# A change to a kernel

A Trainium2 kernel in Tile. Each change is traced through the code before it is run; then its result is given, and at the end why.

## The inputs

From the reference program:

~~~python
D_MODEL = 2048
BATCH = 1
SEQ = 256
DEPTH = 1
SB_HEADS = 16
SB_HEAD_DIM = 128
SB_BLOCK = 128
GDN_HEADS = 16
GDN_K_DIM = 128
GDN_V_DIM = 128
GDN_CONV = 4
GDN_CHUNK = 64
D_FF = -(-8 * D_MODEL // (3 * 256)) * 256
EPS = 1e-6
D_SB = SB_HEADS * SB_HEAD_DIM
D_GDN_K = GDN_HEADS * GDN_K_DIM
D_GDN_V = GDN_HEADS * GDN_V_DIM
D_GDN_QKV = 2 * D_GDN_K + D_GDN_V
IN_SPLITS = (D_SB, D_SB, D_SB, D_GDN_QKV, D_GDN_V, GDN_HEADS, GDN_HEADS, D_MODEL, D_MODEL)
IN_OFFSETS = tuple(int(o) for o in np.cumsum(IN_SPLITS)[:-1])
D_IN = int(sum(IN_SPLITS))
kernel_name = 'hybrid_stickbreak_gdn_adaln_block'
_drawn_inputs = setup_inputs
def setup_inputs(seed: int = 0) -> dict:
    key = jax.random.key(seed)
    ks = jax.random.split(key, 20)
    f32 = jnp.float32
    nrm = lambda k, shape, s: jax.random.normal(k, shape, f32) * s
    gain = lambda k, shape: 1.0 + 0.02 * jax.random.normal(k, shape, f32)
    dt = jnp.exp(jax.random.uniform(ks[10], (DEPTH, GDN_HEADS), f32, np.log(1e-3), np.log(1e-1)))
    return {
        'x': nrm(ks[0], (BATCH, SEQ, D_MODEL), 1.0),
        'c': nrm(ks[1], (BATCH, D_MODEL), 1.0),
        'w_mod': nrm(ks[2], (DEPTH, D_MODEL, 6 * D_MODEL), 0.5 * D_MODEL ** -0.5),
        'b_mod': nrm(ks[3], (DEPTH, 6 * D_MODEL), 0.02),
        'norm1_w': gain(ks[4], (DEPTH, D_MODEL)),
        'w_in': nrm(ks[5], (DEPTH, D_MODEL, D_IN), D_MODEL ** -0.5),
        'q_norm_w': gain(ks[6], (DEPTH, SB_HEAD_DIM)),
        'k_norm_w': gain(ks[7], (DEPTH, SB_HEAD_DIM)),
        'conv_w': nrm(ks[8], (DEPTH, GDN_CONV, D_GDN_QKV), GDN_CONV ** -0.5),
        'a_log': jnp.log(jax.random.uniform(ks[9], (DEPTH, GDN_HEADS), f32, 1.0, 16.0)),
        'dt_bias': dt + jnp.log(-jnp.expm1(-dt)),
        'o_norm_w': gain(ks[11], (DEPTH, GDN_V_DIM)),
        'p_a': nrm(ks[12], (DEPTH, D_SB, D_MODEL), D_SB ** -0.5),
        'p_b': nrm(ks[13], (DEPTH, D_GDN_V, D_MODEL), D_GDN_V ** -0.5),
        'w_out': nrm(ks[14], (DEPTH, D_MODEL, D_MODEL), D_MODEL ** -0.5),
        'norm2_w': gain(ks[15], (DEPTH, D_MODEL)),
        'w_gate': nrm(ks[16], (DEPTH, D_MODEL, D_FF), D_MODEL ** -0.5),
        'w_up': nrm(ks[17], (DEPTH, D_MODEL, D_FF), D_MODEL ** -0.5),
        'w_down': nrm(ks[18], (DEPTH, D_FF, D_MODEL), D_FF ** -0.5),
    }
def setup_inputs(seed=0):
    import zlib
    import numpy as np
    out = dict(_drawn_inputs(seed))
    spreads = {}
    factors = {'b_mod': 2.701,
     'norm1_w': 8.0,
     'q_norm_w': 22.054,
     'k_norm_w': 21.933,
     'a_log': 2.87,
     'o_norm_w': 8.0,
     'norm2_w': 8.0}
    for name, (base, spread) in spreads.items():
        noise = np.random.default_rng([zlib.crc32(name.encode()), seed]).standard_normal(out[name].shape)
        drawn = base * np.exp(spread * noise) if base else spread * noise
        out[name] = __import__('jax').numpy.asarray(drawn.astype(out[name].dtype))
    for name, factor in factors.items():
        out[name] = (out[name] * factor).astype(out[name].dtype)
    return out
~~~

## The kernel

This version passes the check below. Parts that the changes do not touch are left out, as marked.

~~~python
from collections import deque
from contextlib import ExitStack
import numpy as np
import concourse.bass as bass
import concourse.tile as tile
from concourse import mybir
F32 = mybir.dt.float32
F32R = mybir.dt.float32r
AF = mybir.ActivationFunctionType
ALU = mybir.AluOpType
AX = mybir.AxisListType
PSUM = bass.MemoryType.PSUM
P = 128
D = 2048
T = 256
NB = T // P
KT = D // P
H = 16
HG = 4
NG = H // HG
# ... lines 21 to 30 stand in the diff
OFF_GQ, OFF_GK, OFF_GV = 6144, 8192, 10240
OFF_Z, OFF_BA, OFF_GA, OFF_GB = 12288, 14336, 14368, 16416
def shape_constants():
    r = np.arange(P)[:, None]
    c = np.arange(P)[None, :]
    q = np.arange(64)[None, :]
    cols = [
        (r == c),
        np.ones((P, P)),
        (r <= c),
        (r > c),
# ... lines 42 to 48 stand in the diff
class Job:
    def __init__(self, w, c0, act, done, kt=KT, chan=False, pump=2, hooks=None, before=None, tag="acc", kb=0):
        self.w, self.c0, self.act, self.done = w, c0, act, done
        self.kt, self.chan, self.pump = kt, chan, pump
        self.hooks = hooks or {}
        self.before = before
        self.tag, self.kb = tag, kb
def body(tc, cst, x, c, w_mod, b_mod, norm1_w, w_in, q_norm_w, k_norm_w, conv_w, a_log, dt_bias,
# ... lines 57 to 59 left out
    x, w_mod, b_mod, w_in, p_a, p_b, w_out, w_gate, w_up, w_down, out, conv_w = (
        t[0] for t in (x, w_mod, b_mod, w_in, p_a, p_b, w_out, w_gate, w_up, w_down, out, conv_w))
    xv = x.rearrange("(b p) d -> p b d", p=P)
    cp = ctx.enter_context(tc.tile_pool(name="cp", bufs=1))
    wp = ctx.enter_context(tc.tile_pool(name="wp", bufs=1))
    big = ctx.enter_context(tc.tile_pool(name="big", bufs=6))
    ps = ctx.enter_context(tc.tile_pool(name="ps", bufs=4, space=PSUM))
    def bank(name, tag="ms"):
        return ps.tile([P, 512], F32, tag=tag, name=name)
    def s16(name, dt=F32):
        return big.tile([P, 16, T], dt, tag="s16", name=name)
    def mm(o, lhsT, rhs, start=True, stop=True):
        nc.tensor.matmul(o, lhsT=lhsT, rhs=rhs, start=start, stop=stop, skip_group_check=True)
    def tt(o, a, b, op):
        nc.vector.tensor_tensor(out=o, in0=a, in1=b, op=op)
    def stt(o, a, s, b, op0, op1, **kw):
        nc.vector.scalar_tensor_tensor(out=o, in0=a, scalar=s, in1=b, op0=op0, op1=op1, **kw)
    def act(o, i, f, **kw):
        nc.scalar.activation(out=o, in_=i, func=f, **kw)
    def f32(t):
        return t.bitcast(F32)
    cs = cp.tile([P, 8 * P + 64 * len(LEVELS)], F32, name="cs")
    nc.sync.dma_start(out=cs, in_=cst)
    ident, ones, triU, triL, negtriL, negones, maskS, m1 = (cs[:, i * P:(i + 1) * P] for i in range(8))
    xmask = [cs[:, 8 * P + 64 * i:8 * P + 64 * (i + 1)] for i in range(len(LEVELS))]
    rmask = cp.tile([P, 4, P], F32R, name="rmask")
# ... lines 86 to 91 stand in the diff
    crow = cp.tile([96, 2, P], F32, name="crow")
    nc.gpsimd.memset(rows, 0.0)
    nc.sync.dma_start(out=rows[32:48], in_=c.rearrange("o (k p) -> (o k) p", p=P))
    nc.sync.dma_start(out=rows[0:16], in_=norm1_w.rearrange("o (k p) -> (o k) p", p=P))
# ... lines 96 to 101 left out
    pb = bank("pb_cols")
    tr(pb[:, 0:P], rows)
# ... lines 104 to 106 left out
    qkw = cp.tile([P, 2], F32, name="qkw")
    nc.vector.tensor_scalar(out=qkw[:, 0:1], in0=cols[:, 48:49], scalar1=ISD, scalar2=None, op0=ALU.mult)
    nc.vector.tensor_copy(out=qkw[:, 1:2], in_=cols[:, 49:50])
    half = cp.tile([P, 16], F32, name="half")
    nc.gpsimd.memset(half, -0.5)
    def rsqrt(o, i):
        nc.gpsimd.tensor_tensor(out=o, in0=i, in1=half[:, 0:o.shape[-1]], op=ALU.pow)
    def mod_steps(i, acc, tag, width, bufs):
        v0 = i * D
        nc.gpsimd.memset(acc, 0.0)
        nc.sync.dma_start(out=acc[0:1], in_=b_mod[v0:v0 + D].rearrange("(o d) -> o d", o=1))
        parts = [(k, j) for k in range(KT) for j in range(0, D, width)]
        tiles = {}
        def load(n):
            k, j = parts[n]
            t = wp.tile([P, width], F32, tag=tag, name=f"wm{i}_{n}", bufs=bufs)
# ... lines 123 to 125 left out
        for n, (k, j) in enumerate(parts):
            if n + 1 < len(parts):
                load(n + 1)
            t = tiles.pop(n)
            stt(acc[:, j:j + width], t, cc[:, k:k + 1], acc[:, j:j + width], ALU.mult, ALU.add)
            yield
    def mod_cols(acc, o):
        for j in range(2):
            b = bank("pb_mod")
            for i in range(8):
                k = 8 * j + i
                mm(b[:, i * 64:(i + 1) * 64], acc[:, k * P:(k + 1) * P], ones[:, 0:64])
            nc.vector.tensor_copy(out=o[:, 8 * j:8 * j + 8], in_=b[:, 0:512:64])
            yield
    def mod_bcast(acc, o, pool):
        for j in range(4):
            sl = slice(j * 512, (j + 1) * 512)
            hi = pool.tile([P, 512], F32R, tag="c2", name="bch", bufs=4)
            lo = pool.tile([P, 512], F32R, tag="c2", name="bcl", bufs=4)
            nc.scalar.copy(out=hi, in_=acc[:, sl])
            tt(lo, acc[:, sl], f32(hi), ALU.subtract)
            yield
            b = bank("pb_bc")
            mm(b, onesr, hi, True, False)
            mm(b, onesr, lo, False, True)
            nc.scalar.copy(out=o[:, sl], in_=b)
            yield
    chains = deque()
    tph = {}
    credit = [0.0]
    def pump(n):
        credit[0] = min(credit[0] + n, 3.0) if n < 100 else n
        n = int(credit[0])
        credit[0] -= n
        while n > 0 and chains:
            try:
                next(chains[0])
                n -= 1
            except StopIteration:
                chains.popleft()
    def drain():
        while chains:
            pump(1000)
    background = deque()
    def pump_bg(n=1):
        while n > 0 and background and "tp" in tph:
            try:
                next(background[0])
# ... lines 174 to 179 stand in the diff
        steps += [(j, q) for j in jobs for q in range(j.kt // 2)]
        ns = len(steps)
        raws, splits = {}, {}
        def load(n):
            j, q = steps[n]
            r = wp.tile([P, 2, 512], F32, tag="raw", name="raw", bufs=RAWS)
            nc.sync.dma_start(out=r, in_=j.w[j.kb * P + q * 256:j.kb * P + (q + 1) * 256, j.c0:j.c0 + 512].rearrange("(k p) n -> p k n", p=P))
            raws[n] = r
        def split(n):
            r = raws.pop(n)
            wh = wp.tile([P, 2, 512], F32R, tag="wh", name="wh", bufs=3)
            wl = wp.tile([P, 2, 512], F32R, tag="wl", name="wl", bufs=3)
            nc.scalar.copy(out=wh, in_=r)
            tt(wl, r, f32(wh), ALU.subtract)
# ... lines 194 to 206 stand in the diff
                j.acc = [bank("acc", j.tag) for _ in range(2)]
            wh, wl = splits.pop(n)
            acc = j.acc
            for kk in range(2):
                k = q * 2 + kk
                if k in j.hooks:
                    j.hooks[k]()
                ah, al = j.act()
                ka = j.kb + k
                first, last = k == 0, k == j.kt - 1
                if j.chan:
                    for cb in range(4):
                        o = acc[cb // 2][:, (cb % 2) * T:(cb % 2 + 1) * T]
                        s = slice(cb * P, (cb + 1) * P)
                        mm(o, wh[:, kk, s], ah[:, ka], first and cb % 2 == 0, False)
                        mm(o, wh[:, kk, s], al[:, ka], False, False)
                        mm(o, wl[:, kk, s], ah[:, ka], False, last)
                else:
                    for b in range(NB):
                        s = slice(b * P, (b + 1) * P)
                        mm(acc[b], ah[:, ka, s], wh[:, kk], first, False)
                        mm(acc[b], al[:, ka, s], wh[:, kk], False, False)
                        mm(acc[b], ah[:, ka, s], wl[:, kk], False, last)
                if n < n_outer and sums:
# ... lines 231 to 233 left out
                pump(j.pump)
# ... lines 235 to 237 left out
            if q == j.kt // 2 - 1:
                j.done(acc)
    tps_cm = tc.tile_pool(name="tps", bufs=1, reuse_waits="tile")
    tps = tps_cm.__enter__()
    acc01 = big.tile([P, 2, D], F32, tag="s16", name="acc01")
    accb = big.tile([P, 2, D], F32, tag="s16", name="accb")
    nc.gpsimd.memset(acc01, 0.0)
    nc.sync.dma_start(out=acc01[0:1, 0], in_=b_mod[D:2 * D].rearrange("(o d) -> o d", o=1))
# ... lines 246 to 248 left out
    def u_sums(pi):
        k0, kn = pieces[pi]
        c0, cn = k0 * P, kn * P
# ... lines 252 to 276 left out
    for _ in range(8):
        next(sums[0])
    xs = big.tile([P, NB, D], F32, tag="s16", name="xs")
# ... lines 280 to 302 left out
    for j in range(KT // 2):
        pt = bank("pb_u")
# ... lines 305 to 308 left out
        nc.scalar.copy(out=xT[:, 2 * j:2 * j + 2], in_=pt.rearrange("p (a t) -> p a t", t=T))
    wbah = tps.tile([P, KT, 32], F32R, name="wbah")
    wbal = tps.tile([P, KT, 32], F32R, name="wbal")
    nc.scalar.copy(out=wbah, in_=wba)
    tt(wbal, wba, f32(wbah), ALU.subtract)
    uh, ul = s16("uh", F32R), s16("ul", F32R)
    uact = lambda: (uh, ul)
    pba = []
    def u_piece(pi):
        k0, kn = pieces[pi]
        for _ in sums.pop():
# ... lines 320 to 336 left out
    beta = cp.tile([P, NB, H], F32, name="beta")
    gt = cp.tile([P, NB, H], F32, name="gt")
    gth = cp.tile([P, NB, H], F32R, name="gth")
    gtl = cp.tile([P, NB, H], F32R, name="gtl")
    egc = cp.tile([P, NB, H], F32, name="egc")
    edec = cp.tile([P, H], F32, name="edec")
    def gdn_scalars():
        baT = cp.tile([32, T], F32, name="baT")
        nc.vector.tensor_copy(out=baT, in_=pba[0][0:32, 0:T])
        pt = bank("pb_ba2")
# ... lines 347 to 353 left out
        act(gs[:, 0], ba[:, :, 0:16], AF.Exp, scale=-1.0)
        nc.vector.tensor_scalar(out=gs[:, 0], in0=gs[:, 0], scalar1=1.0, scalar2=None, op0=ALU.add)
        nc.vector.reciprocal(out=beta, in_=gs[:, 0])
        y = gs[:, 1]
        tt(y, ba[:, :, 16:32], adt[:, 1:2, :].to_broadcast([P, NB, H]), ALU.add)
        act(gs[:, 2], y, AF.Abs)
        act(gs[:, 2], gs[:, 2], AF.Exp, scale=-1.0)
        act(gs[:, 2], gs[:, 2], AF.Ln, bias=1.0)
        stt(gs[:, 3], y, 0.0, gs[:, 2], ALU.max, ALU.add)
        act(ea, adt[:, 0], AF.Exp)
        stt(gt, gs[:, 3], -1.0, ea.unsqueeze(1).to_broadcast([P, NB, H]), ALU.mult, ALU.mult)
        nc.scalar.copy(out=gth, in_=gt)
        tt(gtl, gt, f32(gth), ALU.subtract)
        pg = bank("pb_g")
        mm(pg[:, 0:32], triU, gt.rearrange("p a b -> p (a b)"))
        mm(pg[:, 32:48], triL, gt[:, 0])
        act(egc, pg[:, 0:32].rearrange("p (a b) -> p a b", b=H), AF.Exp)
        act(edec, pg[:, 32:48], AF.Exp)
    def bc(v, n=P):
        return v.unsqueeze(2).to_broadcast([P, v.shape[1], n])
    def mid(v, n):
        return v.unsqueeze(1).to_broadcast([P, n, v.shape[1]])
    def four(b):
        return b.rearrange("p (h n) -> p h n", h=4)
    def conv_done(dst, blk, part=None):
        def done(acc):
            if part is not None:
                for i in range(2):
                    tt(part[:, i], acc[i], part[:, i], ALU.add)
                acc = [part[:, i] for i in range(2)]
            for cb in range(4):
                ch = blk * 4 + cb
                src = acc[cb // 2][:, (cb % 2) * T:(cb % 2 + 1) * T]
                d = dst[:, cb]
                w = lambda tap: cwv[:, tap * 48 + ch:tap * 48 + ch + 1]
                act(d, src, AF.Copy, scale=w(3))
                for tap in (2, 1, 0):
                    s = 3 - tap
# ... lines 392 to 403 stand in the diff
        u0 = four(wB[:, 2, 512:1024])
        u0e = four(wB[:, 3, 0:512])
# ... lines 406 to 578 stand in the diff
        tph["tp"] = tph["cm"].__enter__()
        tph["obp"] = big.tile([P, NB, D], F32, tag="s16", name="obp")
        gdn_scalars()
    part = []
    def park(i):
        def done(acc):
            if not part:
                part.append(big.tile([P, 4, 2, 512], F32, tag="s16", name="part"))
            for n in range(2):
                nc.scalar.copy(out=part[0][:, i, n], in_=acc[n])
        return done
    jobs = []
    outer = ([], [])
    for g in range(NG):
        tl = {}
# ... lines 594 to 599 stand in the diff
            def done(acc, tl=tl, n=n, i=i, g=g, begin=begin):
                if g == 0 and n == "q":
                    open_phase()
# ... lines 603 to 609 stand in the diff
            piece_hook = lambda lo, hi: {k0: (lambda pi=pi: u_piece(pi)) for pi, (k0, _) in enumerate(pieces)
# ... lines 611 to 622 stand in the diff
            oa["h"], oa["l"] = s16("oah", F32R), s16("oal", F32R)
            tc.keep_in_program_order(nc.scalar.preload_act_table_set("natural_log_exp_and_others"))
        tp = tph["tp"]
# ... lines 626 to 654 stand in the diff
            mm(z[:, T:W3], kT[:, h, P:T], qT[:, h, P:T])
# ... lines 656 to 690 stand in the diff
            mm(po[:, P:T], vs[:, 1, hc], wt[:, T:W3], False, True)
# ... lines 692 to 701 stand in the diff
            def done(acc, tl=tl, n=n, g=g):
# ... lines 703 to 711 stand in the diff
        yield from mod_steps(i, acc, "mraw", 1024, 2)
        yield from mod_cols(acc, mcols[:, slot])
    background.append(mod_col_task(3, 3))
    background.append(mod_col_task(4, 2))
    st = {}
    def ga_begin():
        st["ga"] = big.tile([P, NB, D], F32, tag="s16", name="ga")
    def ga_done(n):
        def done(acc):
            for b in range(NB):
# ... lines 722 to 731 stand in the diff
    jobs = []
    def pa_done(n):
        def done(acc):
            for b in range(NB):
                d = st["ga"][:, b, n * 512:(n + 1) * 512]
                tt(d, acc[b], d, ALU.mult)
        return done
    for n in range(4):
        jobs.append(Job(p_a, n * 512, lambda: (oa["h"], oa["l"]), pa_done(n)))
    def split_out(o_h, o_l, pt, k0, b, scale=None):
        oh = o_h[:, k0:k0 + 4, b * P:(b + 1) * P]
        ol = o_l[:, k0:k0 + 4, b * P:(b + 1) * P]
        if scale is None:
            nc.scalar.copy(out=oh, in_=four(pt))
            tt(ol, four(pt), f32(oh), ALU.subtract)
        else:
            act(oh, four(pt), AF.Copy, scale=scale)
            stt(ol, four(pt), scale, f32(oh), ALU.mult, ALU.subtract)
    def transpose_chain(src, o_h, o_l, k0, scale=None):
        for b in range(NB):
            pt = bank("pb_tr")
            for i in range(4):
                tr(pt[:, i * P:(i + 1) * P], src(b)[:, i * P:(i + 1) * P])
            yield
            split_out(o_h, o_l, pt, k0, b, scale)
# ... lines 757 to 759 left out
    def z_done(n):
        def done(acc):
            for b in range(NB):
                zs = tq.tile([P, 512], F32, tag="c2", name="zs", bufs=4)
                act(zs, acc[b], AF.Silu)
                d = tph["obp"][:, b, n * 512:(n + 1) * 512]
                tt(d, d, zs, ALU.mult)
            chains.append(transpose_chain(lambda b: tph["obp"][:, b, n * 512:(n + 1) * 512], st["obh"], st["obl"], n * 4, onc))
        return done
# ... lines 769 to 772 left out
    def gb_done(n):
        def done(acc):
# ... lines 775 to 779 left out
    def pb_begin():
        drain()
        st["mh"], st["ml"] = s16("mh", F32R), s16("ml", F32R)
    def pb_done(n):
        def done(acc):
# ... lines 785 to 790 left out
    for n in range(4):
        jobs.append(Job(p_b, n * 512, lambda: (st["obh"], st["obl"]), pb_done(n), pump=1,
                        before=pb_begin if n == 0 else None))
    def gate_task(i, key):
        acc = tq.tile([P, D], F32, tag="macc2", name="macc2", bufs=1)
        yield from mod_steps(i, acc, "mraw", 1024, 2)
# ... lines 797 to 803 left out
    def wo_done(n):
        def done(acc):
            for b in range(NB):
                sl = slice(n * 512, (n + 1) * 512)
# ... lines 808 to 813 left out
    for n in range(4):
        jobs.append(Job(w_out, n * 512, lambda: (st["mh"], st["ml"]), wo_done(n), pump=1,
                        before=wo_begin if n == 0 else None, hooks={12: drain} if n == 0 else None))
# ... lines 817 to 824 left out
        hn = big.tile([P, NB, D], F32, tag="s16", name="hn")
# ... lines 826 to 832 left out
    def norm_apply(src, A, B, oh, ol):
        for j in range(KT // 2):
            pt = bank("pb_u")
# ... lines 836 to 850 left out
    for part, (f0, nf) in enumerate(((0, 6), (6, 5))):
# ... lines 852 to 854 left out
            fb = [big.tile([P, 4, 1024], F32R, tag="s16", name=f"ff{i}") for i in range(3)]
            st["fb"] = fb
        class FF:
# ... lines 858 to 862 left out
            def __getitem__(self, key):
                _, k, s = key
# ... lines 865 to 870 left out
        def g_done(f):
            def done(acc):
                st["sg"] = []
                for b in range(NB):
                    t = tq.tile([P, 512], F32, tag="sg", name="sg", bufs=4)
                    act(t, acc[b], AF.Silu)
                    st["sg"].append(t)
            return done
        def up_done(f):
            def done(acc):
# ... lines 881 to 884 left out
                chains.append(transpose_chain(lambda b: sg[b], fh, fl, f * 4))
            return done
        for f in range(nf):
            c0 = (f0 + f) * 512
            jobs.append(Job(w_gate, c0, u2act, g_done(f), pump=1, before=half_begin if f == 0 else None))
            jobs.append(Job(w_up, c0, u2act, up_done(f), pump=1))
# ... lines 891 to 893 left out
        def dn_done(n, part):
            def done(acc):
                sl = slice(n * 512, (n + 1) * 512)
                for b in range(NB):
                    t = tq.tile([P, 512], F32, tag="c2", name="dt", bufs=4)
                    tt(t, acc[b], st["g2"][:, sl], ALU.mult)
                    hd = st["h"][:, b, sl]
                    tt(hd, hd, t, ALU.add)
                    if part:
                        nc.sync.dma_start(out=out[b * P:(b + 1) * P, sl], in_=hd)
            return done
        for n in range(4):
            jobs.append(Job(w_down[f0 * 512:(f0 + nf) * 512], n * 512,
                            lambda: (FF(st["fb"], 0), FF(st["fb"], 1)), dn_done(n, part), kt=nf * 4, pump=1,
                            before=dn_begin if n == 0 else None, hooks={nf * 4 - 4: drain} if n == 0 else None))
# ... lines 909 to 914 stand in the diff
        'o_norm_w', 'p_a', 'p_b', 'w_out', 'norm2_w', 'w_gate', 'w_up', 'w_down']
def kernel(**inputs):
    import concourse.bacc as _bacc
    from concourse.bass_utils import run_bass_kernel_spmd as _run
# ... lines 919 to 921 left out
    for name, a in feed:
        arrays[f"in_{name}"] = a
        args.append(nc.dram_tensor(f"in_{name}", a.shape, mybir.dt.from_np(a.dtype), kind="ExternalInput").ap())
    o = nc.dram_tensor("out_0", (1, T, D), F32, kind="ExternalOutput").ap()
# ... lines 926 to 929 left out
~~~

## The check

Each version is built for the chip and then run in the instruction-level simulator with its race detector on. The run must end, and the outputs must be finite and agree with the reference within bounds. A version can fail by a data race, a semaphore race, a deadlock, NaN or inf, wrong values, a read of memory that it has not written, or a refusal by the build. The simulator fills memory that was never written with NaN and refuses most reads of bytes that still belong to an earlier tile. Tile gives a tile its slot at its first write; tiles of one tag take their slots in the order in which the code first writes them, while other ready work may be reordered; a deadlock over slots is found when the kernel is built.

## Change 1, to the kernel above

~~~diff
--- before.py
+++ after.py
@@ -21,10 +21,17 @@
 DFF = 5632
 EPS = 1e-6
 RAWS = 6
-PUMP_G = 1.5
-PUMP_G2 = 2.5
+PUMP_G2 = 1.4
+PUMP_GL = 1.1
+PUMP_S = 1.0
+PUMP_GA = 1.6
 BGF = 120
-PUMP_S = 2.0
+AHEAD = 2
+H2 = 5
+F_G = 1
+F_BV = 1
+ORD = 1
+ORD2 = 0
 LEVELS = (2, 4, 8, 16, 32)
 ISD = float(128 ** -0.5)
 OFF_SBQ, OFF_SBK, OFF_SBV = 0, 2048, 4096
@@ -42,7 +49,7 @@
         -1.0 * (r > c),
         -np.ones((P, P)),
         (r < c),
-        -1.0 * ((r % 2 == 1) & (c == r - 1)),
+        ((r % 2 == 1) & (c == r - 1)),
     ]
     cols += [((r // s) == 2 * (q // s)) for s in LEVELS]
     return np.ascontiguousarray(np.concatenate([np.asarray(m, np.float32) for m in cols], axis=1))
@@ -86,6 +93,7 @@
     for i, m in enumerate((triU, negtriL, negones, ones)):
         nc.scalar.copy(out=rmask[:, i], in_=m)
     triUr, negtriLr, negonesr, onesr = (rmask[:, i] for i in range(4))
+    xm = [m.bitcast(mybir.dt.uint32) for m in xmask]
     def tr(o, i):
         nc.tensor.transpose(o, i, ident)
     rows = cp.tile([P, P], F32, name="rows")
@@ -174,6 +182,15 @@
                 n -= 1
             except StopIteration:
                 background.popleft()
+    guard = []
+    def order():
+        if ORD:
+            g = tc.manual_schedule(engines={mybir.EngineType.PE})
+            g.__enter__()
+            guard.append(g)
+    def unorder():
+        while guard:
+            guard.pop().__exit__(None, None, None)
     def run_jobs(jobs, bg_every=0, outer=(), bg_from=0):
         steps = [(j, q) for group in outer for q in range(group[0].kt // 2) for j in group]
         n_outer = len(steps)
@@ -194,13 +211,16 @@
             splits[n] = (wh, wl)
         for n in range(min(RAWS - 1, ns)):
             load(n)
-        split(0)
+        for n in range(AHEAD):
+            split(n)
         tick = 0
         for n, (j, q) in enumerate(steps):
             if n + RAWS - 1 < ns:
                 load(n + RAWS - 1)
-            if n + 1 < ns:
-                split(n + 1)
+            if n == n_outer and (outer or ORD2):
+                order()
+            if n + AHEAD < ns:
+                split(n + AHEAD)
             if q == 0:
                 if j.before:
                     j.before()
@@ -392,12 +412,14 @@
                     stt(d[:, s:], src[:, :T - s], w(tap), d[:, s:], ALU.mult, ALU.add)
             act(dst, dst, AF.Silu)
         return done
+    GDN_ORDER = ("K0 D0 K1 KK0 D1 T0 V0 X0 KK1 Q0 T1 X0 V1 Q0 A0 X0 X1 Q0 Q1 B0 X0 X1 A1 Q0 Q1 B1 X0 X1 . Q0 Q1 . "
+                 "Y0 X1 . W0 Q1 . U0 X1 . S0 Q1 . S1 Y1 O0 . W1 R1 . U1 . . O1 . E1").split()
     def gdn_chain(g, qT, kT, vT):
         hs = slice(g * HG, (g + 1) * HG)
         wA, wB = (big.tile([P, 4, 1024], F32, tag="s16", name=f"gw{i}") for i in range(2))
         sysv = lambda t: t.rearrange("p (s n) -> p s n", n=P)
         bv, L, Dm, attT = (sysv(wA[:, i]) for i in range(4))
-        U, Tm, att = (sysv(wB[:, i]) for i in range(3))
+        U, Tm = (sysv(wB[:, i]) for i in range(2))
         tp = tph["tp"]
         obp = tph["obp"]
         X = wB[:, 2, 0:512].rearrange("p (s n) -> p s n", n=64)
@@ -406,173 +428,194 @@
         k0 = four(wB[:, 3, 512:1024])
         rr = tp.tile([P, 2, 16], F32, tag="rr", name="rr", bufs=2)
         r = rr[:, 1]
-        sqj = tp.tile([P, 512], F32, tag="h2", name="sqj", bufs=4)
-        for i, src in enumerate((kT, qT)):
-            for cch in range(NB):
-                ts = slice(cch * P, (cch + 1) * P)
-                b = bank("pb_k")
-                for h in range(HG):
-                    tr(b[:, h * P:(h + 1) * P], src[:, h, ts])
-                if i == 0 and cch == 0:
-                    nc.scalar.copy(out=k0, in_=four(b))
-                for h in range(HG):
-                    n = (1 - i) * 8 + cch * HG + h
-                    act(sqj[:, h * P:(h + 1) * P], b[:, h * P:(h + 1) * P], AF.Square, accum_out=rr[:, 0, n:n + 1])
-                yield
-            n8 = slice((1 - i) * 8, (1 - i) * 8 + 8)
-            nc.vector.tensor_scalar(out=rr[:, 0, n8], in0=rr[:, 0, n8], scalar1=EPS, scalar2=None, op0=ALU.add)
-            rsqrt(r[:, n8], rr[:, 0, n8])
-            yield
-            if i == 0:
-                rk = r[:, 8:16]
-                two = lambda v: v.rearrange("p (c h) -> p c h", c=NB)
-                co = tp.tile([P, 3, 8], F32, tag="co", name="co", bufs=2)
-                tt(two(co[:, 0]), beta[:, :, hs], two(rk), ALU.mult)
-                tt(co[:, 1], co[:, 0], rk, ALU.mult)
-                tt(co[:, 2, 0:4], co[:, 1, 4:8], egc[:, 1, hs], ALU.mult)
-                brk, brk2, bge = co[:, 0], co[:, 1], co[:, 2, 0:4]
-                yield
-        for cch in range(NB):
-            ts = slice(cch * P, (cch + 1) * P)
-            s4 = slice(cch * HG, (cch + 1) * HG)
-            b = bank("pb_v")
-            for h in range(HG):
-                tr(b[:, h * P:(h + 1) * P], vT[:, h, ts])
-            tt(bv[:, s4], four(b), bc(brk[:, s4]), ALU.mult)
-            yield
-            Gh, Gl = (four(tp.tile([P, 512], F32R, tag="h2", name=f"G{i}", bufs=4)) for i in range(2))
-            tt(Gh, mid(triL, HG), bc(f32(gth)[:, cch, hs]), ALU.mult)
-            tt(Gl, mid(triL, HG), bc(f32(gtl)[:, cch, hs]), ALU.mult)
-            yield
-            b = bank("pb_d")
-            mm(b, triUr, Gh, True, False)
-            mm(b, triUr, Gl, False, True)
-            act(Dm[:, s4], four(b), AF.Exp)
-            yield
-        for cch in range(NB):
-            ts = slice(cch * P, (cch + 1) * P)
-            s4 = slice(cch * HG, (cch + 1) * HG)
-            b = bank("pb_kk")
-            for h in range(HG):
-                s = cch * HG + h
-                mm(b[:, h * P:(h + 1) * P], kT[:, h, ts], kT[:, h, ts])
-            for h in range(HG):
-                s = cch * HG + h
-                stt(L[:, s], b[:, h * P:(h + 1) * P], brk2[:, s:s + 1], Dm[:, s], ALU.mult, ALU.mult)
-            yield
-            b = bank("pb_qk")
-            for h in range(HG):
-                mm(b[:, h * P:(h + 1) * P], qT[:, h, ts], kT[:, h, ts])
-            tt(att[:, s4], four(b), Dm[:, s4], ALU.mult)
-            yield
-            b = bank("pb_at")
-            for h in range(HG):
-                tr(b[:, h * P:(h + 1) * P], att[:, cch * HG + h])
-            tt(attT[:, s4], four(b), mid(triU, HG), ALU.mult)
-            yield
+        rq, rk = r[:, 0:8], r[:, 8:16]
+        co = tp.tile([P, 3, 8], F32, tag="co", name="co", bufs=2)
+        brk, nbrk2, bge = co[:, 0], co[:, 1], co[:, 2, 0:4]
+        sso = tp.tile([P, 4, 8], F32, tag="sso", name="sso", bufs=2)
         flat = lambda t: t.rearrange("p s n -> p (s n)")
-        tt(Tm, L, mid(m1, 8), ALU.mult)
-        yield
-        tt(Tm, Tm, mid(ident, 8), ALU.add)
-        yield
-        nc.vector.transpose(out=flat(U), in_=flat(Tm))
-        yield
-        for li, s in enumerate(LEVELS):
-            odd = U.rearrange("p y (b t s) -> p y b t s", t=2, s=s)[:, :, :, 1, :]
-            b = bank("pb_x")
-            for y_ in range(8):
-                mm(b[:, y_ * 64:(y_ + 1) * 64].rearrange("p (b s) -> p b s", s=s), L[:, y_], odd[:, y_])
-                if y_ == 3:
-                    yield
-            tt(X, b.rearrange("p (y n) -> p y n", n=64), mid(xmask[li], 8), ALU.mult)
-            yield
-            b = bank("pb_q")
-            for y_ in range(8):
-                mm(b[:, y_ * 64:(y_ + 1) * 64], Tm[:, y_], X[:, y_])
-                if y_ == 3:
-                    yield
-            tt(odd, odd, b.rearrange("p (y b s) -> p y b s", y=8, s=s), ALU.subtract)
-            yield
-            if s < 32:
-                nc.vector.transpose(out=flat(Tm), in_=flat(U))
-                yield
+        h2 = lambda n, dt=F32: four(tp.tile([P, 512], dt, tag="h2", name=n, bufs=H2))
+        level = [0, 0]
         H64 = slice(0, 64)
         L64 = slice(64, 128)
-        b = bank("pb_t")
-        for y_ in range(8):
-            nc.tensor.transpose(b[H64, y_ * 64:(y_ + 1) * 64], U[H64, y_, H64], ident[H64, H64])
-        nc.scalar.copy(out=Tm[H64, :, H64], in_=b[H64].rearrange("p (y n) -> p y n", n=64))
+        hold = {}
+        def gates(c):
+            Gh, Gl = h2("Gh", F32R), h2("Gl", F32R)
+            for h in range(HG):
+                hh = g * HG + h
+                if F_G:
+                    act(Gh[:, h], triL, AF.Copy, scale=f32(gth)[:, c, hh:hh + 1])
+                    act(Gl[:, h], triL, AF.Copy, scale=f32(gtl)[:, c, hh:hh + 1])
+            if not F_G:
+                tt(Gh, mid(triL, HG), bc(f32(gth)[:, c, hs]), ALU.mult)
+                tt(Gl, mid(triL, HG), bc(f32(gtl)[:, c, hs]), ALU.mult)
+            hold["G", c] = Gh, Gl
+        def step(op, c):
+            ts = slice(c * P, (c + 1) * P)
+            s4 = slice(c * HG, (c + 1) * HG)
+            sys = range(c * HG, (c + 1) * HG)
+            lo4 = slice(c * 256, (c + 1) * 256)
+            ph = lambda b, h: b[:, h * P:(h + 1) * P]
+            if op in "KT":
+                src, n0 = (kT, 8) if op == "K" else (qT, 0)
+                b = bank("pb_" + op)
+                for h in range(HG):
+                    tr(ph(b, h), src[:, h, ts])
+                if op == "K" and c == 0:
+                    nc.scalar.copy(out=k0, in_=four(b))
+                j = h2("sqj")
+                for h in range(HG):
+                    n = n0 + c * HG + h
+                    act(j[:, h], ph(b, h), AF.Square, accum_out=rr[:, 0, n:n + 1])
+                n4 = slice(n0 + c * HG, n0 + (c + 1) * HG)
+                nc.vector.tensor_scalar(out=rr[:, 0, n4], in0=rr[:, 0, n4], scalar1=EPS, scalar2=None, op0=ALU.add)
+                rsqrt(r[:, n4], rr[:, 0, n4])
+                if op == "K":
+                    tt(brk[:, s4], beta[:, c, hs], rk[:, s4], ALU.mult)
+                    stt(nbrk2[:, s4], brk[:, s4], -1.0, rk[:, s4], ALU.mult, ALU.mult)
+                    if c:
+                        tt(bge, nbrk2[:, 4:8], egc[:, 1, hs], ALU.mult)
+            elif op == "D":
+                Gh, Gl = hold.pop(("G", c))
+                b = bank("pb_d")
+                mm(b, triUr, Gh, True, False)
+                mm(b, triUr, Gl, False, True)
+                act(Dm[:, s4], four(b), AF.Exp)
+                if c == 0:
+                    gates(1)
+            elif op == "V":
+                b = bank("pb_v")
+                for h in range(HG):
+                    tr(ph(b, h), vT[:, h, ts])
+                if F_BV:
+                    for h in range(HG):
+                        act(bv[:, c * HG + h], ph(b, h), AF.Copy, scale=brk[:, c * HG + h:c * HG + h + 1])
+                else:
+                    tt(bv[:, s4], four(b), bc(brk[:, s4]), ALU.mult)
+            elif op == "KK":
+                b = bank("pb_kk")
+                for h in range(HG):
+                    mm(ph(b, h), kT[:, h, ts], kT[:, h, ts])
+                for h, s in enumerate(sys):
+                    stt(L[:, s], ph(b, h), nbrk2[:, s:s + 1], Dm[:, s], ALU.mult, ALU.mult)
+                te, to = Tm[:, s4, 0:P:2], Tm[:, s4, 1:P:2]
+                tt(te, L[:, s4, 0:P:2], mid(m1[:, 0:P:2], 4), ALU.mult)
+                nc.scalar.copy(out=to, in_=mid(ident[:, 1:P:2], 4))
+                tt(te, te, mid(ident[:, 0:P:2], 4), ALU.add)
+                nc.vector.transpose(out=flat(U[:, s4]), in_=flat(Tm[:, s4]))
+            elif op == "A":
+                att = (u0e, u0)[c]
+                b = bank("pb_qk")
+                for h in range(HG):
+                    mm(ph(b, h), qT[:, h, ts], kT[:, h, ts])
+                tt(att, four(b), Dm[:, s4], ALU.mult)
+            elif op == "B":
+                att = (u0e, u0)[c]
+                b = bank("pb_at")
+                for h in range(HG):
+                    tr(ph(b, h), att[:, h])
+                tt(attT[:, s4], four(b), mid(triU, HG), ALU.mult)
+            elif op in "XQ":
+                li = level[c]
+                s = LEVELS[li]
+                odd = U[:, s4].rearrange("p y (b t s) -> p y b t s", t=2, s=s)[:, :, :, 1, :]
+                b = bank("pb_" + op)[:, 0:256]
+                if op == "X":
+                    for h, y in enumerate(sys):
+                        mm(b[:, h * 64:(h + 1) * 64].rearrange("p (b s) -> p b s", s=s), L[:, y], odd[:, h])
+                    nc.scalar.copy(out=X[:, s4], in_=b.rearrange("p (y n) -> p y n", n=64))
+                else:
+                    for h, y in enumerate(sys):
+                        mm(b[:, h * 64:(h + 1) * 64], Tm[:, y], X[:, y])
+                    nc.vector.copy_predicated(out=odd, mask=xm[li].rearrange("p (b s) -> p b s", s=s).unsqueeze(1)
+                                              .to_broadcast([P, 4, 64 // s, s]),
+                                              data=b.rearrange("p (y b s) -> p y b s", y=4, s=s))
+                    if s < 32:
+                        nc.vector.transpose(out=flat(Tm[:, s4]), in_=flat(U[:, s4]))
+                    level[c] += 1
+            elif op == "Y":
+                b = bank("pb_X")
+                for h, y in enumerate(sys):
+                    mm(b[H64, h * 64:(h + 1) * 64], L[L64, y, H64], U[L64, y, L64])
+                nc.scalar.copy(out=X[H64, s4], in_=b[H64, 0:256].rearrange("p (y n) -> p y n", n=64))
+                b = bank("pb_t")
+                for h, y in enumerate(sys):
+                    nc.tensor.transpose(b[H64, h * 64:(h + 1) * 64], U[H64, y, H64], ident[H64, H64])
+                nc.vector.tensor_copy(out=Tm[H64, s4, H64], in_=b[H64, 0:256].rearrange("p (y n) -> p y n", n=64))
+            elif op == "W":
+                b = bank("pb_Q")
+                for h, y in enumerate(sys):
+                    mm(b[H64, h * 64:(h + 1) * 64], Tm[H64, y, H64], X[H64, y])
+                nc.scalar.copy(out=U[H64, s4, L64], in_=b[H64, 0:256].rearrange("p (y n) -> p y n", n=64))
+            elif (op, c) == ("U", 0):
+                b = bank("pb_u0")
+                for h in range(HG):
+                    mm(ph(b, h), U[:, h], bv[:, h])
+                tt(u0e, four(b), bc(edec[:, hs]), ALU.mult)
+                nc.scalar.copy(out=u0, in_=four(b))
+            elif (op, c) == ("S", 0):
+                b = bank("pb_s")
+                for h in range(HG):
+                    mm(ph(b, h), k0[:, h], u0e[:, h])
+                hold["S"] = S = h2("S")
+                nc.scalar.copy(out=S, in_=four(b))
+            elif (op, c) == ("O", 0):
+                b = bank("pb_o0")
+                for h in range(HG):
+                    mm(ph(b, h), attT[:, h], u0[:, h])
+                j = h2("sqj")
+                for h in range(HG):
+                    act(j[:, h], ph(b, h), AF.Square, accum_out=sso[:, 0, h:h + 1])
+                nc.scalar.copy(out=obp[:, 0, g * 512:(g + 1) * 512], in_=b)
+            elif (op, c) == ("S", 1):
+                b = bank("pb_ks")
+                for h in range(HG):
+                    mm(ph(b, h), kT[:, h, P:], hold["S"][:, h])
+                t1 = h2("t1")
+                tt(t1, four(b), bc(bge), ALU.mult)
+                tt(bv[:, HG:], bv[:, HG:], t1, ALU.add)
+            elif op == "R":
+                b = bank("pb_qs")
+                for h in range(HG):
+                    mm(ph(b, h), qT[:, h, P:], hold["S"][:, h])
+                hold["o"] = o1 = h2("o1")
+                tt(o1, four(b), bc(egc[:, 1, hs]), ALU.mult)
+            elif (op, c) == ("U", 1):
+                b = bank("pb_u1")
+                for h in range(HG):
+                    mm(ph(b, h), U[:, HG + h], bv[:, HG + h])
+                hold["u1"] = u1 = h2("u1")
+                nc.scalar.copy(out=u1, in_=four(b))
+            elif (op, c) == ("O", 1):
+                b = bank("pb_o1")
+                for h in range(HG):
+                    mm(ph(b, h), attT[:, HG + h], hold["u1"][:, h])
+                o1 = hold["o"]
+                tt(o1, four(b), o1, ALU.add)
+                j = h2("sqj")
+                for h in range(HG):
+                    act(j[:, h], o1[:, h], AF.Square, accum_out=sso[:, 0, HG + h:HG + h + 1])
+            elif op == "E":
+                tt(sso[:, 1], sso[:, 0], rq, ALU.mult)
+                tt(sso[:, 1], sso[:, 1], rq, ALU.mult)
+                nc.vector.tensor_scalar(out=sso[:, 1], in0=sso[:, 1], scalar1=1.0 / (128 * 128), scalar2=EPS,
+                                        op0=ALU.mult, op1=ALU.add)
+                rsqrt(sso[:, 2], sso[:, 1])
+                stt(sso[:, 3], sso[:, 2], ISD, rq, ALU.mult, ALU.mult)
+                dst0, dst1 = (obp[:, i, g * 512:(g + 1) * 512] for i in range(2))
+                o1 = hold["o"]
+                for h in range(HG):
+                    sl = slice(h * P, (h + 1) * P)
+                    act(dst0[:, sl], dst0[:, sl], AF.Copy, scale=sso[:, 3, h:h + 1])
+                    act(dst1[:, sl], o1[:, h], AF.Copy, scale=sso[:, 3, HG + h:HG + h + 1])
+            else:
+                raise ValueError(op)
+        gates(0)
         yield
-        b = bank("pb_x")
-        for y_ in range(8):
-            mm(b[H64, y_ * 64:(y_ + 1) * 64], L[L64, y_, H64], U[L64, y_, L64])
-        nc.vector.tensor_copy(out=X[H64], in_=b[H64].rearrange("p (y n) -> p y n", n=64))
         yield
-        b = bank("pb_q")
-        for y_ in range(8):
-            mm(b[H64, y_ * 64:(y_ + 1) * 64], Tm[H64, y_, H64], X[H64, y_])
-        nc.vector.tensor_scalar(out=U[H64, :, L64], in0=b[H64].rearrange("p (y n) -> p y n", n=64), scalar1=-1.0,
-                                scalar2=None, op0=ALU.mult)
-        yield
-        b = bank("pb_u0")
-        for h in range(HG):
-            mm(b[:, h * P:(h + 1) * P], U[:, h], bv[:, h])
-        nc.scalar.copy(out=u0, in_=four(b))
-        tt(u0e, four(b), bc(edec[:, hs]), ALU.mult)
-        yield
-        b = bank("pb_s")
-        for h in range(HG):
-            mm(b[:, h * P:(h + 1) * P], k0[:, h], u0e[:, h])
-        S = four(tp.tile([P, 512], F32, tag="h2", name="S", bufs=4))
-        nc.scalar.copy(out=S, in_=four(b))
-        yield
-        bo0 = bank("pb_o0")
-        for h in range(HG):
-            mm(bo0[:, h * P:(h + 1) * P], attT[:, h], u0[:, h])
-        sso = tp.tile([P, 4, 8], F32, tag="sso", name="sso", bufs=2)
-        sqj = tp.tile([P, 512], F32, tag="h2", name="sqj", bufs=4)
-        for h in range(HG):
-            act(sqj[:, h * P:(h + 1) * P], bo0[:, h * P:(h + 1) * P], AF.Square, accum_out=sso[:, 0, h:h + 1])
-        dst0 = obp[:, 0, g * 512:(g + 1) * 512]
-        nc.scalar.copy(out=dst0, in_=bo0)
-        yield
-        b = bank("pb_ks")
-        for h in range(HG):
-            mm(b[:, h * P:(h + 1) * P], kT[:, h, P:], S[:, h])
-        t1 = four(tp.tile([P, 512], F32, tag="h2", name="t1", bufs=4))
-        tt(t1, four(b), bc(bge), ALU.mult)
-        tt(bv[:, HG:], bv[:, HG:], t1, ALU.subtract)
-        yield
-        b = bank("pb_qs")
-        for h in range(HG):
-            mm(b[:, h * P:(h + 1) * P], qT[:, h, P:], S[:, h])
-        o1 = four(tp.tile([P, 512], F32, tag="h2", name="o1", bufs=4))
-        tt(o1, four(b), bc(egc[:, 1, hs]), ALU.mult)
-        yield
-        b = bank("pb_u1")
-        for h in range(HG):
-            mm(b[:, h * P:(h + 1) * P], U[:, HG + h], bv[:, HG + h])
-        u1 = four(tp.tile([P, 512], F32, tag="h2", name="u1", bufs=4))
-        nc.scalar.copy(out=u1, in_=four(b))
-        yield
-        b = bank("pb_o1")
-        for h in range(HG):
-            mm(b[:, h * P:(h + 1) * P], attT[:, HG + h], u1[:, h])
-        tt(o1, four(b), o1, ALU.add)
-        sqj = tp.tile([P, 512], F32, tag="h2", name="sqj", bufs=4)
-        for h in range(HG):
-            act(sqj[:, h * P:(h + 1) * P], o1[:, h], AF.Square, accum_out=sso[:, 0, HG + h:HG + h + 1])
-        yield
-        rq = r[:, 0:8]
-        tt(sso[:, 1], sso[:, 0], rq, ALU.mult)
-        tt(sso[:, 1], sso[:, 1], rq, ALU.mult)
-        nc.vector.tensor_scalar(out=sso[:, 1], in0=sso[:, 1], scalar1=1.0 / (128 * 128), scalar2=EPS, op0=ALU.mult, op1=ALU.add)
-        rsqrt(sso[:, 2], sso[:, 1])
-        stt(sso[:, 3], sso[:, 2], ISD, rq, ALU.mult, ALU.mult)
-        yield
-        tt(four(dst0), four(dst0), bc(sso[:, 3, 0:4]), ALU.mult)
-        tt(four(obp[:, 1, g * 512:(g + 1) * 512]), o1, bc(sso[:, 3, 4:8]), ALU.mult)
-        yield
+        for o in GDN_ORDER:
+            if o != ".":
+                step(o[:-1], int(o[-1]))
+            yield
     def open_phase():
         tps_cm.__exit__(None, None, None)
         tph["cm"] = tc.tile_pool(name="tpa", bufs=1, reuse_waits="tile")
@@ -594,6 +637,8 @@
         def begin(tl=tl):
             if "tp" not in tph:
                 return
+            while len(chains) > 1:
+                pump(1)
             for i, n in enumerate("qkv"):
                 tl[n] = tph["tp"].tile([P, HG, T], F32, tag=f"t4{i}", name=f"g{n}", bufs=2)
         for i, n in enumerate("qkv"):
@@ -603,7 +648,6 @@
                     begin()
                 conv_done(tl[n], i * 4 + g, part[0][:, i] if g == 1 else None)(acc)
                 if n == "v":
-                    drain()
                     chains.append(gdn_chain(g, tl["q"], tl["k"], tl["v"]))
             c0 = (OFF_GQ, OFF_GK, OFF_GV)[i] + g * 512
             tag = "ms" if n == "v" else "acc"
@@ -611,12 +655,12 @@
                                          if n == "q" and lo <= k0 < hi}
             bf = begin if i == 0 else None
             if g == 0:
-                outer[1].append(Job(w_in, c0, uact, done, chan=True, pump=PUMP_G, before=bf, tag=tag, hooks=piece_hook(8, 16)))
+                outer[1].append(Job(w_in, c0, uact, done, chan=True, pump=0, before=bf, tag=tag, hooks=piece_hook(8, 16)))
             elif g == 1:
-                outer[0].append(Job(w_in, c0, uact, park(i), kt=8, chan=True, pump=PUMP_G, tag=tag, hooks=piece_hook(0, 8)))
+                outer[0].append(Job(w_in, c0, uact, park(i), kt=8, chan=True, pump=0, tag=tag, hooks=piece_hook(0, 8)))
                 jobs.append(Job(w_in, c0, uact, done, kt=8, kb=8, chan=True, pump=PUMP_G2, before=bf))
             else:
-                jobs.append(Job(w_in, c0, uact, done, chan=True, pump=PUMP_G, before=bf))
+                jobs.append(Job(w_in, c0, uact, done, chan=True, pump=PUMP_G2 if g == 2 else PUMP_GL, before=bf))
     oa = {}
     def sb_chain(g, qs, ks, vs):
         if g == 0:
@@ -626,29 +670,38 @@
         w = big.tile([P, 4, 1024], F32, tag="s16", name="sbw")
         qT, kT = (w[:, i].rearrange("p (h t) -> p h t", h=HG) for i in range(2))
         rest = w[:, 2:4].rearrange("p a b -> p (a b)")
-        s8 = tp.tile([P, 2, 16], F32, tag="s8", name="s8", bufs=2)
-        sqj = tp.tile([P, 512], F32, tag="h2", name="sqj", bufs=4)
+        s8 = tp.tile([P, 2, 16], F32, tag="rr", name="s8", bufs=2)
+        h2 = lambda n, dt=F32: tp.tile([P, 512], dt, tag="h2", name=n, bufs=H2)
         for i, t in enumerate((qs, ks)):
             for b in range(NB):
+                j = h2("sqj")
                 for h in range(HG):
                     n = i * 8 + b * HG + h
-                    act(sqj[:, h * P:(h + 1) * P], t[:, b, h * P:(h + 1) * P], AF.Square, accum_out=s8[:, 0, n:n + 1])
-                yield
+                    act(j[:, h * P:(h + 1) * P], t[:, b, h * P:(h + 1) * P], AF.Square, accum_out=s8[:, 0, n:n + 1])
+            yield
         nc.vector.tensor_scalar(out=s8[:, 0], in0=s8[:, 0], scalar1=1.0 / P, scalar2=EPS, op0=ALU.mult, op1=ALU.add)
         rsqrt(s8[:, 1], s8[:, 0])
         yield
-        for i, (t, o) in enumerate(((qs, qT), (ks, kT))):
-            for b in range(NB):
-                n = i * 8 + b * HG
-                tt(four(t[:, b]), four(t[:, b]), bc(s8[:, 1, n:n + HG]), ALU.mult)
-                yield
-                pt = bank("pb_sq")
-                for h in range(HG):
-                    tr(pt[:, h * P:(h + 1) * P], t[:, b, h * P:(h + 1) * P])
-                act(o[:, :, b * P:(b + 1) * P], four(pt), AF.Copy, scale=qkw[:, i:i + 1])
-                yield
+        def scale(i, b):
+            t = (qs, ks)[i]
+            n = i * 8 + b * HG
+            tt(four(t[:, b]), four(t[:, b]), bc(s8[:, 1, n:n + HG]), ALU.mult)
+        order = ((0, 0), (1, 0), (0, 1), (1, 1))
+        scale(*order[0])
+        yield
+        for n, (i, b) in enumerate(order):
+            if n < 3:
+                scale(*order[n + 1])
+            yield
+            t, o = ((qs, qT), (ks, kT))[i]
+            pt = bank("pb_sq")
+            for h in range(HG):
+                tr(pt[:, h * P:(h + 1) * P], t[:, b, h * P:(h + 1) * P])
+            act(o[:, :, b * P:(b + 1) * P], four(pt), AF.Copy, scale=qkw[:, i:i + 1])
+            yield
         W3 = T + P
-        for h in range(HG):
+        hold = {}
+        def logits(h):
             par = h % 2
             z = bank("pb_z")
             mm(z[:, 0:T], kT[:, h, 0:P], qT[:, h, :])
@@ -656,35 +709,34 @@
             zz = z[:, 0:W3]
             SP = rest[:, par * W3:(par + 1) * W3]
             ls = rest[:, (2 + par) * W3:(3 + par) * W3]
-            a = tp.tile([P, 512], F32, tag="h2", name="a", bufs=4)[:, 0:W3]
+            a = h2("a")[:, 0:W3]
             act(a, zz, AF.Abs)
-            yield
             act(a, a, AF.Exp, scale=-1.0)
             act(a, a, AF.Ln, bias=1.0)
-            yield
             stt(SP, zz, 0.0, a, ALU.max, ALU.add)
             dsp = SP.rearrange("p (b t) -> p b t", b=3)[:, 0:3:2, :]
             tt(dsp, dsp, mid(maskS, 2), ALU.mult)
-            yield
             stt(ls, zz, 0.0, a, ALU.min, ALU.subtract)
-            SPh = tp.tile([P, 512], F32R, tag="h2", name="SPh", bufs=4)[:, 0:W3]
-            SPl = tp.tile([P, 512], F32R, tag="h2", name="SPl", bufs=4)[:, 0:W3]
+            SPh = h2("SPh", F32R)[:, 0:W3]
+            SPl = h2("SPl", F32R)[:, 0:W3]
             nc.scalar.copy(out=SPh, in_=SP)
             tt(SPl, SP, f32(SPh), ALU.subtract)
-            yield
+            hold["s", h] = SPh, SPl, ls
+        def after(h):
+            SPh, SPl, ls = hold.pop(("s", h))
             pa_ = bank("pb_af")
             mm(pa_[:, 0:W3], negtriLr, SPh, True, False)
             mm(pa_[:, 0:W3], negtriLr, SPl, False, False)
             mm(pa_[:, P:T], negonesr, SPh[:, T:W3], False, False)
             mm(pa_[:, P:T], negonesr, SPl[:, T:W3], False, True)
-            yield
-            wt = tp.tile([P, 512], F32, tag="h2", name="wt", bufs=4)[:, 0:W3]
+            wt = h2("wt")[:, 0:W3]
             tt(wt, pa_[:, 0:W3], ls, ALU.add)
-            yield
             act(wt, wt, AF.Exp)
             dw = wt.rearrange("p (b t) -> p b t", b=3)[:, 0:3:2, :]
             tt(dw, dw, mid(maskS, 2), ALU.mult)
-            yield
+            hold["w", h] = wt
+        def values(h):
+            wt = hold.pop(("w", h))
             po = bank("pb_oa")
             hc = slice(h * P, (h + 1) * P)
             mm(po[:, 0:T], vs[:, 0, hc], wt[:, 0:T], True, False)
@@ -692,10 +744,17 @@
             hh = g * HG + h
             nc.scalar.copy(out=oa["h"][:, hh], in_=po[:, 0:T])
             tt(oa["l"][:, hh], po[:, 0:T], f32(oa["h"][:, hh]), ALU.subtract)
-            yield
+        for n in range(HG + 1):
+            for f, h, gap in ((logits, n, 3), (values, n - 1, 2), (after, n, 2)):
+                if 0 <= h < HG:
+                    f(h)
+                    for _ in range(gap):
+                        yield
     for g in range(NG):
         tl = {}
         def begin(tl=tl):
+            while len(chains) > 1:
+                pump(1)
             for i, n in enumerate("qkv"):
                 tl[n] = tph["tp"].tile([P, NB, 512], F32, tag=f"t4{i}", name=f"s{n}", bufs=2)
         for i, n in enumerate("qkv"):
@@ -703,9 +762,8 @@
                 for b in range(NB):
                     nc.scalar.copy(out=tl[n][:, b], in_=acc[b])
                 if n == "v":
-                    drain()
                     chains.append(sb_chain(g, tl["q"], tl["k"], tl["v"]))
-            jobs.append(Job(w_in, (OFF_SBQ, OFF_SBK, OFF_SBV)[i] + g * 512, uact, done, pump=PUMP_S if g else PUMP_G,
+            jobs.append(Job(w_in, (OFF_SBQ, OFF_SBK, OFF_SBV)[i] + g * 512, uact, done, pump=PUMP_S if g else PUMP_GL,
                             before=begin if i == 0 else None))
     def mod_col_task(i, slot):
         acc = tph["tp"].tile([P, D], F32, tag="macc", name="macc", bufs=1)
@@ -722,10 +780,12 @@
                 act(st["ga"][:, b, n * 512:(n + 1) * 512], acc[b], AF.Sigmoid)
         return done
     for n in range(4):
-        jobs.append(Job(w_in, OFF_GA + n * 512, uact, ga_done(n), pump=PUMP_S, before=ga_begin if n == 0 else None))
+        jobs.append(Job(w_in, OFF_GA + n * 512, uact, ga_done(n), pump=PUMP_GA, before=ga_begin if n == 0 else None,
+                        hooks={14: drain} if n == 1 else None))
     run_jobs(jobs, bg_every=4, outer=outer, bg_from=BGF)
     drain()
     pump_bg(1000)
+    unorder()
     tph["cm"].__exit__(None, None, None)
     tpc = tc.tile_pool(name="tpc", bufs=1, reuse_waits="tile")
     tq = tpc.__enter__()
@@ -909,6 +969,7 @@
     run_jobs(jobs, bg_every=6)
     drain()
     pump_bg(1000)
+    unorder()
     tpc.__exit__(None, None, None)
     ctx.close()
 _INS = ['x', 'c', 'w_mod', 'b_mod', 'norm1_w', 'w_in', 'q_norm_w', 'k_norm_w', 'conv_w', 'a_log', 'dt_bias',
~~~

### Trace

1. Hunks in order.
 - Constants: pump rates, `AHEAD = 2`, `H2 = 5`, `ORD = 1`, `ORD2 = 0`.
 - `m1` loses its minus sign.
 - `xm`: uint32 view of `xmask`.
 - `order`/`unorder`: PE manual schedule from step `n_outer`; splits run two ahead (tags `wh`, `wl`).
 - `gdn_chain` rewritten as a step list: `L` negated, `att` in `u0e`/`u0`, `copy_predicated` into `U`, `h2` with 5 slots.
 - GDN `begin`: pumps to at most one chain; the `drain()` at "v" goes.
 - `sb_chain`: reordered; `s8` takes tag `rr`.
 - GA jobs: `drain` hook at k=14 of job 1. `unorder()` twice.

2. Splits. Before the loop loads 0..4 and splits 0,1 are traced. At step 0: load 5, split 2, matmuls of 0. At step n the live `wh` tiles are n, n+1, n+2, against `bufs=3`; raws live are n+2..n+5, four of six. On the last trips `n + AHEAD < ns` stops the splits. It closes.

3. Sign of the inverse. `nbrk2` is `-brk*rk`, so `L` is the negated matrix. The seed was `L*(-m)+I` and is now `(-L)*m+I`: equal. `te` fills even columns and `to` odd ones; `m1` has c = r-1 with r odd, so its nonzeros lie only in even columns. `Tm[:, s4]` is fully written before `transpose`.

4. Does dropping `X*xmask` spoil values? `triUr`/`triL` give `Dm` = exp(0) = 1 on and above the diagonal, so `L` holds finite values there and X has extra rows. At level s, `U` is block diagonal in blocks of s, and `Tm` holds its transpose within 32×32 blocks, so row block 2b of the product depends only on X rows of block 2b. Those use `L[2b+1, 2b]`, strictly lower. The mask `(r // s) == 2 * (q // s)` selects just rows of block 2b for odd column block b, where `U` was zero, so a copy equals the former subtraction of the opposite sign. Mask words are 0 or 0x3f800000. At s=32 no new transpose is taken, and `Tm` from s=16 is the needed one. It closes.

5. Operands of `copy_predicated`: output [P,4,64/s,s] in SBUF, mask in SBUF from partition 0, data in PSUM. Only one tensor input is from PSUM, which the Trainium skill allows on VectorE. All start at partition 0. The mask bytes come from the `cs` DMA. Three free dims, as the replaced subtraction had.

6. Step list by hand. `"KK" in "KT"` is false, so KK reaches its own branch. X0/Q0 pairs: five before `Y0`. X1/Q1: three by the line break, the fourth around `W0`, the fifth around `S0`; `Y1` follows. D1 pops gates written in D0. A0 writes `u0e`, B0 reads it, U0 rewrites it later; A1/B1 use `u0` likewise before `U0`. `S1` updates `bv[:, HG:]` before `U1`; `bge` is negative and the add replaces the subtract. `W` copies the already negative product. O0 writes `sso[:,0,0:4]`, O1 writes 4:8, E reads all eight. T0/T1 fill `rq` before E. No unwritten read.

7. `h2` slots. GDN start: Gh, Gl, sqj, Gh1, Gl1 = 5, with the first pair last read in D0 after which K1's sqj takes one. End: S, t1, sqj, o1, u1, then sqj reuses a finished slot. SB: wt(n-1), a, SPh, SPl = 4, then `values` reads the old wt before `after` makes a new one. Every allocation finds its victim's last reader already traced.

8. Can the lost `drain()` overfill `t4`? At `begin` of g at most chain g-1 remains, holding one of two slots. Chains advance only through `chains[0]`, so their `s16` and `h2` tiles never interleave. `pump(1)` credits one per call, so the `while` ends.

9. `s16` slots (6). GDN: uh, ul, obp, part, gw0, gw1 = 6; part's last reader is g=1's "v". SB: uh, ul, obp, oah, oal, sbw = 6. The GDN chain takes 2 + 57 = 59 yields. For g=2 the pumps are 48×1.4 = 67, finishing chain 1; what is left of a later chain is forced by the next `begin`, so `oa` starts after gw0/gw1 end.

10. `ga` is a seventh tile: does PE order lock? SB chain yields: 2+1+1+8 = 12, plus 4×(3+2+2) = 28, total 40. During SB g=3 there are 48 pumps, so chain 2 ends. GA job 0 gives 16×1.6 = 25 pumps, so sbw of chain 3 is first written before `ga_done(0)`. That activation waits for sbw. Jobs 0 and 1 hold all four `acc` banks; job 2's matmul waits for job 0's. PE order would lock if chain 3's matmuls came after job 2's, but `hooks={14: drain} if n == 1` traces all of chain 3 inside job 1. ACT is not in the manual schedule, so chain 3's activations can go ahead of the waiting `ga` one. It closes.

11. Other PE waits: `conv_done` needs a `t4` slot whose readers precede it; transposes and matmuls on tag `ms` write one bank each, evacuated within the step, `Y` using two in turn. Background `mod_cols` waits on earlier VectorE sums. `ORD2 = 0` and no `outer` leave the second run unordered; the one guard opened closes.

12. Space, in the `tpa` phase, bytes per partition: big 98304; raw 24576; wh and wl 24576; mraw 8192; t4 24576; h2 10240; macc 8192; rr, co, sso 704. Sum 199360. Against about 208 KiB this leaves about 13,400 for `cp`. Printed `cp` tiles: cs 5376, rmask 2048, rows 512, crow 1024, qkw and half about 96, beta to egc 640, edec 64, baT 1024: 10784. The rest (`cols`, `cwv`, `mcols`, `gs`, others) is left out, so the total cannot be formed; net growth is 2048 - 256 = 1792 bytes. This stays a real but undecided risk.

13. ACT operands: `scale=f32(gth)[:, c, hh:hh+1]` is a per-partition pointer, F32R output into `Gh`. GpSimd `rsqrt` touches SBUF only. `tc.manual_schedule` is a builder call whose rules are not printed.

14. Weighing: no certain fault was met. The riskiest new access is `ga`'s first write under PE order, closed by the `drain` hook in job 1; next come the masked copy, closed by block diagonality, and the tight SBUF total. The forecast is a pass, with a build refusal for space or a slot deadlock as the likeliest alternatives.

Verdict before the run: it passes the check (chance of passing: 82 in 100).

### Result

The version passed the check.

## Why change 1 passed

A near version deadlocked:

~~~text
DeadlockException: Deadlock detected!
Tile wm2_2_8769 (needed by I-8770, InstDMACopy from kernel.py::130) is waiting for a slot of tag 'mraw' of pool 'wp' (bufs=2); all of that tag's slots are held by wm2_0_8710, wm2_1_8712.
Tile ga_7885 (needed by I-8102, InstActivation from kernel.py::84) is waiting for a slot of tag 's16' of pool 'big' (bufs=6); all of that tag's slots are held by oah_5919, oal_5920, obp_1678, sbw_7894, uh_209, ul_210.
Tile acc_8337 (needed by I-8339, InstMatmult from kernel.py::78) is waiting for a slot of tag 'acc' (without tag= or offset=, a tile's tag is its name) of pool 'ps' (bufs=4); all of that tag's slots are held by acc_7886, acc_7887, acc_8110, acc_8111.
[cut]
~~~

From that version to this one:

~~~diff
--- before.py
+++ after.py
@@ -25,4 +25,5 @@
 PUMP_GL = 1.1
 PUMP_S = 1.0
+PUMP_GA = 1.6
 BGF = 120
 AHEAD = 2
@@ -678,5 +679,5 @@
                     n = i * 8 + b * HG + h
                     act(j[:, h * P:(h + 1) * P], t[:, b, h * P:(h + 1) * P], AF.Square, accum_out=s8[:, 0, n:n + 1])
-                yield
+            yield
         nc.vector.tensor_scalar(out=s8[:, 0], in0=s8[:, 0], scalar1=1.0 / P, scalar2=EPS, op0=ALU.mult, op1=ALU.add)
         rsqrt(s8[:, 1], s8[:, 0])
@@ -744,11 +745,10 @@
             nc.scalar.copy(out=oa["h"][:, hh], in_=po[:, 0:T])
             tt(oa["l"][:, hh], po[:, 0:T], f32(oa["h"][:, hh]), ALU.subtract)
-        yield
-        for n in range(HG + 2):
-            for f, h in ((logits, n), (values, n - 2), (after, n - 1)):
+        for n in range(HG + 1):
+            for f, h, gap in ((logits, n, 3), (values, n - 1, 2), (after, n, 2)):
                 if 0 <= h < HG:
                     f(h)
-                    yield
-                    yield
+                    for _ in range(gap):
+                        yield
     for g in range(NG):
         tl = {}
@@ -781,5 +781,6 @@
         return done
     for n in range(4):
-        jobs.append(Job(w_in, OFF_GA + n * 512, uact, ga_done(n), pump=PUMP_S, before=ga_begin if n == 0 else None))
+        jobs.append(Job(w_in, OFF_GA + n * 512, uact, ga_done(n), pump=PUMP_GA, before=ga_begin if n == 0 else None,
+                        hooks={14: drain} if n == 1 else None))
     run_jobs(jobs, bg_every=4, outer=outer, bg_from=BGF)
     drain()
~~~

The riskiest place is `ga` under the PE order. It is the seventh tile of tag `s16`, behind `uh`, `ul`, `obp`, `oah`, `oal` and `sbw`, so its first write, in `ga_done(0)`, needs `sbw` freed, which happens only after the last read of `sbw`: the add of `ls` in `after(3)`, which follows that step's `pb_af` matmuls. Jobs 0 and 1 fill the four `acc` banks. Job 2's first matmul therefore waits for job 0's sigmoid, and `manual_schedule` keeps it ahead of any PE work traced later. The rule, from the code and the message: that chain's PE work up to the `pb_af` matmuls of `after(3)` must be traced before job 2's first matmul.

Here `sb_chain` has 12 + 28 = 40 yields. `PUMP_GA = 1.6` gives about 48 steps in the 30 pumps before k=14 of job 1, and `hooks={14: drain} if n == 1` empties whatever remains. The near version had `pump=PUMP_S`, which is 1.0, and no hook: 32 steps by the end of job 1, while its `after(3)` runs only in step 36 of a chain of 39 yields, so those matmuls came after job 2's first matmul. Its message shows two links of this cycle: `ga_7885` waits with `sbw_7894` among the holders, and `acc_8337` waits on four held banks. The `mraw` wait is likely a follow-on. Neither the rate nor the hook was run alone. That deadlock arises in the build, so nothing reaches a chip.

The trace in hindsight. Step 10 decided it and was right: 40 yields, `ga` as a seventh tile, four `acc` banks held by jobs 0 and 1, and the `drain` hook that traces the chain before job 2. It credits the hook; by count 1.6 × 30 = 48 steps already exceed 40 before k=14, so the hook is the guarantee. The pass settles step 12's open SBUF total and step 13's unprinted `tc.manual_schedule` rules as far as the build goes. Step 12 rested on left-out `cp` tiles, and step 11 was brief on the `mod_cols` waits.

To carry over. When a change pins one engine's program order while a new tile waits for a slot held by a software-pumped chain, count that chain's yields against the pumps before the next matmul on that engine that waits for the new tile's reader or writer. Check that a drain closes the gap.
